# A change to a kernel

A Trainium2 kernel in raw Bass. Each change is traced through the code before it is run; then its result is given, and at the end why.

## The inputs

From the reference program:

~~~python
D_MODEL = 1024
BATCH = 1
SEQ = 512
DEPTH = 1
SSM_WIDTH = D_MODEL // 2
SSM_GROUP = 16
SSM_GROUPS = SSM_WIDTH // SSM_GROUP
SSM_STATE = 64
NSA_HEADS = 8
NSA_KV_GROUPS = 2
HEADS_PER_GROUP = NSA_HEADS // NSA_KV_GROUPS
HEAD_DIM = 64
NSA_WIDTH = NSA_HEADS * HEAD_DIM
CMP_STRIDE = 16
CMP_BLOCK = 2 * CMP_STRIDE
CMP_HIDDEN = 2 * HEAD_DIM
SEL_BLOCK = 64
SEL_TOP_K = 16
WINDOW = 512
Q_BLOCK = 128
D_FF = 4 * D_MODEL
N_MIXERS = 2
KV_WIDTH = 3 * 2 * NSA_KV_GROUPS * HEAD_DIM
IN_WIDTH = SSM_WIDTH + NSA_WIDTH + KV_WIDTH + 3 * NSA_HEADS + N_MIXERS * D_MODEL
EPS = 1e-6
NEG_INF = -1e30
FORCE_BONUS = 1e4
GRID_W = 64
CTX_LEN = 256
D_MIX = D_MODEL
ML_HEADS = 4
ML_HEAD_DIM = 128
ML_WIDTH = ML_HEADS * ML_HEAD_DIM
HG_HEADS = 4
HG_HEAD_DIM = 128
HG_WIDTH = HG_HEADS * HG_HEAD_DIM
ML_COLS = 4 * ML_WIDTH + 4 * ML_HEADS
HG_COLS = 5 * HG_WIDTH
IN_COLS = ML_COLS + HG_COLS
CONV_W = 3
D_FF_2 = 2816
ML_CHUNK = 64
HG_CHUNK = 32
N_MOD = 6
F32 = jnp.float32
def setup_inputs(seed=0):
    out = dict(first_inputs(seed))
    for name, value in second_inputs(seed + 1).items():
        if name != "x":
            out[name + "_2"] = value
    return out
def setup_inputs(seed=0):
    import zlib
    import numpy as np
    out = dict(_drawn_inputs(seed))
    spreads = {}
    factors = {'norm1_g': 6.871,
     'ssm_a_re': 200.0,
     'ssm_a_im': 67.976,
     'ssm_log_dt': 71.592,
     'ssm_b_re': 139.16,
     'ssm_b_im': 132.656,
     'ssm_c_re': 136.72,
     'ssm_c_im': 132.408,
     'ssm_b_glu': 62.05,
     'cmp_pe_k': 8.0,
     'cmp_pe_v': 2.999,
     'q_norm_g': 8.0,
     'k_norm_g': 8.0,
     'norm2_g': 3.147,
     'ctx_2': 5.391,
     'b_mod_2': 2.895,
     'norm1_w_2': 4.337,
     'mlstm_norm_w_2': 56.096,
     'hgrn_lb_logits_2': 24.356,
     'hgrn_norm_w_2': 4.666,
     'c_ctx_2': 4.317,
     'mlstm_conv_w_2': 5.318,
     'norm2_w_2': 8.0}
    for name, (base, spread) in spreads.items():
        noise = np.random.default_rng([zlib.crc32(name.encode()), seed]).standard_normal(out[name].shape)
        drawn = base * np.exp(spread * noise) if base else spread * noise
        out[name] = __import__('jax').numpy.asarray(drawn.astype(out[name].dtype))
    for name, factor in factors.items():
        out[name] = (out[name] * factor).astype(out[name].dtype)
    return out
~~~

## The kernel

This version passes the check below. Parts that the changes do not touch are left out, as marked.

~~~python
import concourse.bass as bass
# ... lines 2 to 7 stand in the diff
AX = mybir.AxisListType
ds = bass.ds
P = 128
T, C, D = 512, 256, 1024
S = C + T
TT, CT, DT = T // P, C // P, D // P
ST = CT + TT
EPS = 1e-6
GROUPS, GROUP, STATE = 32, 16, 64
STEP = P // GROUP
CHUNKS = T // STEP
UT = GROUPS * GROUP // P
HEADS, HD = 8, 64
# ... lines 21 to 24 left out
FF = 4 * D
FT = FF // P
FAR = 2.56e32
MH = 4
FF2 = 2816
F2T = FF2 // P
TAPS = 9
GRID_W, ROWS = 64, 8
# ... lines 33 to 44 left out
VEC0 = VEC["mlstm_conv_w_2"]
# ... lines 46 to 58 stand in the diff
        out[name] = at
        at += n
    return out
T0, C0 = offsets(TILES), offsets(CHUNK_OF)
BANKS, SLOTS = 4, 2
# ... lines 64 to 70 left out
TURN_B = 0.0019350051879882812
# ... lines 72 to 77 stand in the diff
LEVELS = (64, 32, 16, 8, 4, 2, 1)
# ... lines 79 to 81 left out
class Steps:
    def __init__(self, eng, sem):
        self.eng, self.sem, self.base, self.n = eng, sem, 0, 0
# ... lines 85 to 92 left out
    def enter(self, i, steps):
        self.start, self.steps = self.base + self.n, steps
        self.base, self.n = self.start + i * steps, 0
    def leave(self, rounds):
        assert self.n == self.steps, f"{self.n} steps, not {self.steps}"
        self.base, self.n = self.start + rounds * self.steps, 0
def two_block_program(nc, a, out):
    ctx = ExitStack()
# ... lines 101 to 106 stand in the diff
        mean_d = sb("mean_d", [P, P])
# ... lines 108 to 117 left out
        ffn_taps = sb("ffn_taps", [P, TAPS * 2 * F2T])
# ... lines 119 to 122 left out
        wv2 = sb("wv2", [P, HD])
# ... lines 124 to 129 stand in the diff
        rstd = sb("rstd", [P, T])
        root = sb("root", [P, 2, T])
# ... lines 132 to 137 stand in the diff
            for k in shape:
                n *= k
            v = arena[:, at:at + n]
            names = "abcd"[:len(shape)]
            if len(shape) > 1:
                v = v.rearrange(f"p ({' '.join(names)}) -> p {' '.join(names)}",
                                **{k: s for k, s in zip(names[1:], shape[1:])})
            return v
        K = 1024
# ... lines 147 to 163 left out
        AT = 8 * K + GROUPS * (STEP + 1) * GROUP
# ... lines 165 to 176 left out
        AT2 = AT + 12 * K + S5_TERMS * GROUPS + K
# ... lines 178 to 193 left out
        N = AT + 2 * K
# ... lines 195 to 198 left out
        bias = area(N + 7 * K, 2, T)
# ... lines 200 to 207 left out
        y_nsa = area(4 * K, 4, T)
# ... lines 209 to 216 stand in the diff
        ml_k = area(4 * K, MH, S)
# ... lines 218 to 220 left out
        at = 15 * K + MH * SUMS
# ... lines 222 to 239 left out
        at = W2 + CT * T + TT * T // 2 + 2 * TT * P
        y_tok = area(at, TT, P)
        squared = area(at + TT * P, TT, P)
        at = W2 + 6 * S
# ... lines 244 to 256 left out
        h_tok = area(W3 + 4 * T + S, TT, P)
# ... lines 258 to 266 stand in the diff
        def unit_tiles(u):
# ... lines 268 to 275 left out
        banks = [ctx.enter_context(nc.psum_tensor(f"bank{i}", [P, T], F32)) for i in range(8)]
        acc = banks[:BANKS]
# ... lines 278 to 283 left out
        loaded = [sem(f"chunk_loaded{i}") for i in range(SLOTS)]
        chunk_used = sem("chunk_used")
        acc_full = sem("acc_full")
# ... lines 287 to 291 left out
        rstd_ready, h_ready = sem("rstd_ready"), sem("h_ready")
# ... lines 293 to 298 left out
        silu_ready, mod_full, mod_out, mod_in, mod_flipped, mod_ready = (
            sem(n) for n in ("silu_ready", "mod_full", "mod_out", "mod_in", "mod_flipped", "mod_ready"))
        mod_stored = [sem(f"mod_stored{k}") for k in range(2)]
        kv_in, blocks_ready = sem("kv_in"), sem("blocks_ready")
        hid_full, hid_ready, kc_full, kc_sq, kc_mean, kc_ready, vc_full, vc_ready = (
            sem(n) for n in ("hid_full", "hid_ready", "kc_full", "kc_sq", "kc_mean", "kc_ready", "vc_full", "vc_ready"))
        qk_sq, qk_rstd, k_normed, k_dup = (sem(n) for n in ("qk_sq", "qk_rstd", "k_normed", "k_dup"))
# ... lines 306 to 313 stand in the diff
            sem(n) for n in ("g16_ready", "rows_in", "neg_ready", "ln_ready", "rows_ready", "max_out", "cols_ready"))
        lb_logit, lb_sig, lb_ready, same_ready, ones_ready = (
            sem(n) for n in ("lb_logit", "lb_sig", "lb_ready", "same_ready", "ones_ready"))
        z_ctx, z_ready, f_ready, logf_ready, sums_ready, sums_kept = (
            sem(n) for n in ("z_ctx", "z_ready", "f_ready", "logf_ready", "sums_ready", "sums_kept"))
        diff_ready, exp_ready, kq_ready, hg_o, hg_rstd, hg_y, hg_flipped, hg_done = (
            sem(n) for n in ("diff_ready", "exp_ready", "kq_ready", "hg_o", "hg_rstd", "hg_y", "hg_flipped", "hg_done"))
# ... lines 321 to 327 stand in the diff
            return vrows[VEC[name] - at:VEC[name] - at + n, tile, 0:src.shape[1]], src
# ... lines 329 to 337 left out
        for h in range(2):
            half = slice(h * HD, (h + 1) * HD)
# ... lines 340 to 356 left out
        small_loads = [(w_gate[:], a["w_in"][0][:, gate_at:gate_at + 3 * HEADS].rearrange("(k p) n -> p k n", p=P)),
                       (w_mgate[:], a["w_in_2"][0][:, mgate_at:mgate_at + 4 * MH].rearrange("(k p) n -> p k n", p=P)),
                       (mgate_b[:], a["mlstm_gate_b_2"].rearrange("a n -> n a")),
                       (wk2[:, 0], a["cmp_wk2"][0]), (wk2[:, 1], a["cmp_wk2"][0]), (wv2[:], a["cmp_wv2"][0])]
        CONSTS = 10 + HEADS
        def block_cols(kind):
            n = CMP_BLOCK // 2
            return blocks[kind][:].rearrange("p a n -> p (a n)")[:, 0:n * KVG * NCMP]\
                .rearrange("p (k g n) -> p k g n", k=n, g=KVG)
        block = ctx.enter_context(nc.Block())
        def full(eng, t, more=0):
            eng.wait_ge(acc_full, t + 1 + more)
        def copied(eng, t, more=0):
            eng.wait_ge(acc_out[t % BANKS], t // BANKS + 1 + more)
        def out_of(t, ins):
            ins.then_inc(acc_out[t % BANKS], 1)
        cells = iter(range(2, 24))
        def free(eng, place, n=1):
            cell = tick[:, next(cells)].unsqueeze(1)
            (eng.copy(cell, zero[:]) if eng is nc.scalar else eng.memset(cell, 0.0)).then_inc(place, n)
        def vcol(name, k=0):
# ... lines 378 to 386 stand in the diff
                dst = ring[:, n % SLOTS, 0:DT * width].rearrange("p (k n) -> p k n", n=width)
                src = w[:, at:at + width] if isinstance(at, int) else w[:, ds(at, width)]
                src = src.rearrange("(k p) n -> p k n", p=P)
                half = DT // 2
                load(n, (dst[:, :half], src[:, :half]), (dst[:, half:], src[:, half:]), **kw)
# ... lines 392 to 395 left out
            width = 2 * P
# ... lines 397 to 412 left out
            dst = ring[:, g % SLOTS, :].rearrange("p (k n) -> p k n", k=UT)
            load(g, (dst[:, 0:2], w_glu[:, 0:2]), (dst[:, 2:4], w_glu[:, 2:4]))
            gates_at = gate_at + 3 * HEADS
            with sp.Fori(0, DT) as i:
                for m, w in enumerate((a["w_proj_ssm"], a["w_proj_nsa"])):
                    n = C0["merge"] + m
                    dst = ring[:, n % SLOTS, 0:12 * P].rearrange("p (k n) -> p k n", n=P)
                    load(n, (dst[:, 0:DT], w_in[:, ds(i * P + gates_at + m * D, P)].rearrange("(k p) n -> p k n", p=P)),
                         (dst[:, DT:], w[0][:, ds(i * P, P)].rearrange("(k p) n -> p k n", p=P)), i=i, per=2)
            def whole(name, w, chunks):
                with sp.Fori(0, chunks // 2) as i:
# ... lines 424 to 433 stand in the diff
                for k in range(2):
# ... lines 435 to 445 stand in the diff
            with sp.Fori(0, MH) as i:
                for k in range(2):
                    columns(C0["ml_in"] + k, w_in2, i * P + k * MH * P, P, i=i, per=2)
            with sp.Fori(0, MH) as i:
                for k in range(2):
                    n = C0["ml_o"] + k
                    dst = ring[:, n % SLOTS, 0:DT // 2 * P].rearrange("p (k n) -> p k n", n=P)
# ... lines 453 to 468 stand in the diff
                    copied(sp, T0["final"] + 2 * t + k)
                sp.dma_start(out_v[:, t], out_tok[:, t]).then_inc(stored, 16)
            sp.wait_ge(stored, 16 * TT)
        @block.gpsimd
        def _(pool):
# ... lines 474 to 587 left out
            with pool.Fori(0, MH) as i:
# ... lines 589 to 591 left out
                for n in range(2 * TT):
# ... lines 593 to 595 left out
                    else:
# ... lines 597 to 608 stand in the diff
                if t >= BANKS:
                    pe.wait_ge(acc_out[t % BANKS], t // BANKS + more)
            def arrived(n, more=0):
                pe.wait_ge(loaded[n % SLOTS], 32 * (n // SLOTS + 1) + 32 * more)
            def slot(n, k=DT):
                return ring[:, n % SLOTS, :].rearrange("p (k n) -> p k n", k=k)
# ... lines 615 to 816 left out
            with pe.Fori(0, DT) as i:
                for m in range(2):
# ... lines 819 to 821 left out
                    for j, (at, kt, src) in enumerate(((0, DT, hT), (DT, 4, (y_ssm, y_nsa)[m]))):
                        t = T0["merge"] + 2 * m + j
                        claim(t, i)
                        for k in range(kt):
                            ins = pe.matmul(acc[t % BANKS][:], w[:, at + k, :], src[:, k, :], start=k == 0, stop=k == kt - 1)
                            if j == 0 and k == 0:
                                ins.then_inc(chunk_used, 1)
                        ins.then_inc(acc_full, 1)
            def looped(name, src, rounds):
                with pe.Fori(0, rounds) as i:
                    for k in range(2):
                        linear(T0[name] + 2 * k, C0[name] + k, src, i=i, tile_rounds=1, slot_rounds=1)
# ... lines 834 to 858 stand in the diff
            pe.wait_ge(ctx_in, 16)
# ... lines 860 to 993 left out
            with pe.Fori(0, MH) as i:
# ... lines 995 to 1028 left out
                ins.then_inc(acc_full, 1)
            for b in range(MH * 8 - 4, MH * 8):
                copied(pe, T0["ml"] + b)
# ... lines 1032 to 1065 stand in the diff
                for k in range(2):
                    b = T0["final"] + 2 * t + k
                    claim(b)
                    for c in range(4):
                        ins = flip(acc[b % BANKS][:, c * P:(c + 1) * P], hT[:, 4 * k + c, t * P:(t + 1) * P])
                    ins.then_inc(acc_full, 1)
        @block.scalar
        def _(sc):
# ... lines 1074 to 1195 left out
            with sc.Fori(0, KVG) as gi:
                def exps(n):
# ... lines 1198 to 1203 left out
                    for m in range(2):
                        ins = sc.activation(prob[:, n % 2, m, 0:w], score[:, n % 2, m, 0:w], ACT.Exp,
                                            bias=st[:, 4 + m:5 + m], accum_out=st[:, 7 + m:8 + m])
                    ins.then_inc(prob_ready, 1)
                exps(0)
                for n in range(QUERIES):
# ... lines 1210 to 1214 left out
                        sc.wait_ge(o_full, gi * QUERIES + n - 1)
# ... lines 1216 to 1221 stand in the diff
                  .then_inc(gelu_done, 1)
# ... lines 1223 to 1227 left out
            for m in range(UT):
                t = T0["glu"] + m
                full(sc, t)
                out_of(t, sc.activation(yT[:, m].rearrange("p s j -> p (s j)"), acc[t % BANKS][:], ACT.Sigmoid,
                                        bias=vcol("ssm_b_glu", m)))
            with sc.Fori(0, DT) as i:
                sc.wait_ge(merged_ready, i + 1)
                for m in range(2):
# ... lines 1236 to 1251 stand in the diff
            for c in range(4):
# ... lines 1253 to 1264 left out
            def shifted(dst, shift, col, scaled):
                for c in range(DT):
                    sc.wait_ge(h_scaled, scaled + c + 1)
                    sc.activation(dst[:, c, :], dst[:, c, :], ACT.Identity, bias=mod[:, shift * DT + c, col:col + 1])\
                      .then_inc(h_ready, 1)
# ... lines 1270 to 1402 left out
            with sc.Fori(0, MH) as i:
# ... lines 1404 to 1416 left out
                for b in range(TT):
                    sc.wait_ge(ml_h, TT * i + b + 1)
                    last = step.mark(sc.activation(squared[:, b, :], h_tok[:, b, :], ACT.Square,
                                                   accum_out=stat2[:, 0, TT + b:TT + b + 1]))
                step.wait(last)
# ... lines 1422 to 1444 stand in the diff
            inverse_root(rstd[:], stat[:]).then_inc(rstd_ready, 1)
# ... lines 1446 to 1451 left out
        def _(ve):
            step = Steps(ve, dve_step)
            def product(out, x, y):
                return ve.tensor_tensor(out, x, y, ALU.mult)
# ... lines 1456 to 1490 left out
            def norm(gain, start):
                ve.wait_ge(rstd_ready, start + 1)
                for c in range(DT):
                    ve.scalar_tensor_tensor(hT[:, c, :], xT[:, c, :], vcol(gain, c), rstd[:], ALU.mult, ALU.mult)\
                      .then_inc(h_ready, 1)
# ... lines 1496 to 1727 left out
            def residual(name, rounds, gain=None):
                with ve.Fori(0, rounds) as i:
                    for k in range(4):
                        t = T0[name] + k
                        full(ve, t, 4 * i)
                        x = xT[:, ds(4 * i + k, 1), :].rearrange("p a n -> p (a n)")
                        if gain is None:
                            out_of(t, ve.tensor_tensor(x, acc[t % BANKS][:], x, ALU.add))
                        else:
                            out_of(t, ve.scalar_tensor_tensor(x, acc[t % BANKS][:], mod[:, ds(gain * DT + k + 4 * i, 1), 0],
                                                              x, ALU.mult, ALU.add))
            def residual_done(name):
# ... lines 1740 to 1756 stand in the diff
            ve.wait_ge(lb_sig, 2)
# ... lines 1758 to 1763 left out
            for k, (name, scale, col) in enumerate((("norm1_w_2", 1, 0), ("norm1_w_2", 1, 1), ("norm2_w_2", 4, 0))):
                last = step.mark(ve.scalar_tensor_tensor(amod[:, k], mod[:, scale * DT:(scale + 1) * DT, col], 1.0,
                                                         vec[:, VEC[name]:VEC[name] + DT], ALU.add, ALU.mult))
            step.wait(last)
            def scaled(dst, src, gain, r):
                for c in range(DT):
                    ve.scalar_tensor_tensor(dst[:, c, :], src[:, c, :], amod[:, gain, c:c + 1], r, ALU.mult, ALU.mult)\
                      .then_inc(h_scaled, 1)
# ... lines 1772 to 1904 left out
            with ve.Fori(0, MH) as i:
# ... lines 1906 to 1952 left out
                out_of(t + 7, ve.scalar_tensor_tensor(ml_q[:, ds(i, 1), :], acc[(t + 7) % BANKS][:].unsqueeze(1),
                                                      vec[:, ds(i + VEC["mlstm_norm_w_2"], 1)], o_sig.unsqueeze(1),
                                                      ALU.mult, ALU.mult))
# ... lines 1956 to 1975 stand in the diff
# ... lines 1976 to 1997 left out
~~~

## The check

Each version is built for the chip and then run in the instruction-level simulator with its race detector on. The run must end, and the outputs must be finite and agree with the reference within bounds. A version can fail by a data race, a semaphore race, a deadlock, NaN or inf, wrong values, a read of memory that it has not written, or a refusal by the build. The simulator fills memory that was never written with NaN and refuses most reads of bytes that still belong to an earlier tile.

## Change 1, to the kernel above

~~~diff
--- before.py
+++ after.py
@@ -2,6 +2,7 @@
 from concourse import mybir
 from contextlib import ExitStack
 F32 = mybir.dt.float32
+F32R = mybir.dt.float32r
 U8 = mybir.dt.uint8
 ACT = mybir.ActivationFunctionType
 ALU = mybir.AluOpType
@@ -46,13 +47,13 @@
 VEC1 = VEC["pe"]
 TILES = (("params", 4), ("x", DT), ("u", UT), ("q", 4), ("kernel", 8), ("bt", 8), ("kv", 6), ("gates", 1),
          ("state", 4), ("v_tok", 2), ("qk_norm", 6), ("y", 4), ("o_nsa", 4), ("glu", UT), ("merge", 32),
-         ("out1", DT), ("up1", FT), ("down1", DT),
+         ("out1", DT), ("up1_0", FT // 2), ("down1_0", DT), ("up1_1", FT // 2), ("down1_1", DT),
          ("ctx", 4), ("gate_rows", 2), ("v2", 12), ("gate_cols", 1), ("hg_in", 16), ("hg", 64), ("ml", 32),
-         ("out2", DT), ("up2", 2 * F2T), ("down2", DT), ("final", 8))
+         ("out2", DT), ("up2_0", 24), ("down2_0", DT), ("up2_1", 20), ("down2_1", DT), ("final", 8))
 CHUNK_OF = (("u", 2), ("q", 2), ("kv", 3), ("mod0", 8), ("cmp", 2), ("mod1", 8), ("mod2", 8), ("glu", 1),
             ("merge", 16), ("out1", 4),
-            ("up1", 16), ("down1", 16), ("v2", 4), ("hg_in", 8), ("ml_in", 8),
-            ("ml_o", 8), ("out2", 4), ("up2", F2T), ("down2", 16))
+            ("up1_0", 8), ("down1_0", 8), ("up1_1", 8), ("down1_1", 8), ("v2", 4), ("hg_in", 8), ("ml_in", 8),
+            ("ml_o", 8), ("out2", 4), ("up2_0", 12), ("down2_0", 8), ("up2_1", 10), ("down2_1", 8))
 def offsets(plan):
     at, out = 0, {}
     for name, n in plan:
@@ -72,6 +73,10 @@
 TURN_C = TWO_PI - TURN_A - TURN_B
 ROUND = 12582912.0
 ATT_STEPS = 136
+SPLITS1 = 32
+SPLIT0 = {name: C0[name] - C0["up1_0"] for name in ("up1_0", "down1_0", "up1_1", "down1_1")}
+SPLIT0.update((name, C0[name] - C0["up2_0"] + SPLITS1) for name in ("up2_0", "down2_0", "up2_1", "down2_1"))
+F2_HALF = (12, 10)
 SEGS = (P + 1) * ST
 SUMS = 2 * SEGS + 16
 PRE_F, SUF_B, PRE_B, CTX_F = (2 * SEGS + k for k in (0, 4, 8, 10))
@@ -101,6 +106,9 @@
     with ctx:
         def sb(name, shape, dt=F32):
             return ctx.enter_context(nc.sbuf_tensor(name, shape, dt))
+        def parts(**shapes):
+            with ExitStack() as shared:
+                return [shared.enter_context(nc.sbuf_tensor(name, [P, *shape], F32R)) for name, shape in shapes.items()]
         def sem(name):
             return ctx.enter_context(nc.semaphore(name))
         ident = sb("ident", [P, P])
@@ -124,6 +132,7 @@
         mod = sb("mod", [P, NMOD * DT, 2])
         silu_c = sb("silu_c", [P, DT, 2])
         xT = sb("xT", [P, DT, T])
+        hT_hi, = parts(hT_hi=(DT, T))
         hT = sb("hT", [P, DT, T])
         ring = sb("ring", [P, SLOTS, DT * 2 * P])
         sq = sb("sq", [P, 2, T])
@@ -132,6 +141,8 @@
         tick = sb("tick", [P, 24])
         zero = sb("zero", [P, 1])
         same = sb("same", [P, len(LEVELS), P], U8)
+        act_hi, act_lo, h_lo, w_hi, w_lo = parts(act_hi=(FT // 2, T), act_lo=(FT // 2, T), h_lo=(DT, T),
+                                                 w_hi=(SLOTS, DT * 2 * P), w_lo=(SLOTS, DT * 2 * P))
         arena = sb("arena", [P, ARENA])
         def area(at, *shape):
             n = 1
@@ -209,8 +220,12 @@
         merged = area(N, DT, T)
         sig = area(N + 4 * K, 2, T)
         prod = area(N + 5 * K, 2, 2, T)
-        act = area(0, FT, T)
-        relu = area(AT2, 4, T)
+        act_high = area(0, FT // 2, T)
+        h_new = area(8 * K, DT, T)
+        w_high = area(FT * T + DT * T, SLOTS, DT * 2 * P)
+        assert FT * T + DT * T + 2 * SLOTS * DT * 2 * P == 28 * K
+        relu = area(28 * K, 2, T)
+        relu2 = root
         ml_q = area(0, MH, T)
         hg_g = area(2 * K, MH, T)
         y_all = area(0, 2 * MH, T)
@@ -258,9 +273,9 @@
         weight = area(W3 + 5 * T + S, 2, ST, T)
         assert W3 + 5 * T + S + 2 * ST * T <= 15 * K + MH * SUMS
         causal = area(W2, 2, P)
-        act2 = area(0, F2T, T)
-        raw = area(11 * K, 4, T)
-        conv = area(13 * K, 4, T)
+        raw = area(28 * K, 4, T)
+        conv = area(30 * K, 4, T)
+        gated = area(32 * K, 2, T)
         out_tok = area(0, TT, D)
         sums_v = sums[:, :, 0:2 * SEGS].rearrange("p h (d a n) -> p h d a n", d=2, a=ST)
         ek, eq, eq_b = sq, root, rstd
@@ -306,8 +321,10 @@
         qn_ready, score_full, cscore_full, score_ready, prob_ready, cprob_ready = (
             sem(n) for n in ("qn_ready", "score_full", "cscore_full", "score_ready", "prob_ready", "cprob_ready"))
         pt_full, pt_out, cpt_out, o_full, o_ready = (sem(n) for n in ("pt_full", "pt_out", "cpt_out", "o_full", "o_ready"))
-        merged_ready, x1_ready, relu_ready, act_ready = (
-            sem(n) for n in ("merged_ready", "x1_ready", "relu_ready", "act_ready"))
+        merged_ready, x1_ready, act_hi_ready, act_ready = (
+            sem(n) for n in ("merged_ready", "x1_ready", "act_hi_ready", "act_ready"))
+        h_new_ready, h_hi_ready = sem("h_new_ready"), sem("h_hi_ready")
+        hi_ready, split_ready, split_used = sem("hi_ready"), sem("split_ready"), sem("split_used")
         stored = sem("stored")
         ctx_in, h_scaled = sem("ctx_in"), sem("h_scaled")
         g16_ready, rows_in, neg_ready, ln_ready, rows_ready, max_out, cols_ready = (
@@ -321,7 +338,8 @@
         max_in, qk_conv, qk_ready, gap_ready, w_ready, p_ready, p_masked, ml_o, ml_h, ml_rstd, ml_y = (
             sem(n) for n in ("max_in", "qk_conv", "qk_ready", "gap_ready", "w_ready", "p_ready", "p_masked", "ml_o",
                              "ml_h", "ml_rstd", "ml_y"))
-        conv_ready, silu2_ready, act2_ready = (sem(n) for n in ("conv_ready", "silu2_ready", "act2_ready"))
+        conv_ready, silu2_ready, gated_ready, gated_hi_ready, act2_ready = (
+            sem(n) for n in ("conv_ready", "silu2_ready", "gated_ready", "gated_hi_ready", "act2_ready"))
         out_ready = sem("out_ready")
         def rows(at, name, src, tile=0):
             n = src.shape[0]
@@ -378,9 +396,12 @@
             return vec[:, VEC[name] + k:VEC[name] + k + 1]
         @block.sync
         def _(sp):
-            def load(n, *pairs, i=0, per=0):
-                if n >= SLOTS or per:
-                    sp.wait_ge(chunk_used, n - SLOTS + 1 + i * per)
+            skipped = [0]
+            def load(n, *pairs, i=0, per=0, split=None):
+                if split is not None:
+                    sp.wait_ge(split_ready, split + 1 + i * per)
+                elif n >= SLOTS or per:
+                    sp.wait_ge(chunk_used, n - SLOTS + 1 - skipped[0] + i * per)
                 for dst, src in pairs:
                     sp.dma_start(dst, src).then_inc(loaded[n % SLOTS], 16)
             def columns(n, w, at, width, **kw):
@@ -424,10 +445,21 @@
                     for k in range(2):
                         columns(C0[name] + k, w, i * (2 * width) + k * width, width, i=i, per=2)
             whole("out1", a["w_out"][0], 4)
-            whole("up1", a["w_up"][0], 16)
-            with sp.Fori(0, 4) as i:
-                for k in range(4):
-                    columns(C0["down1"] + k, a["w_down"][0][k * D:(k + 1) * D, :], i * width, width, i=i, per=4)
+            for h in range(2):
+                n, q = C0[f"up1_{h}"], SPLIT0[f"up1_{h}"]
+                w = a["w_up"][0][:, h * FF // 2:(h + 1) * FF // 2]
+                if h == 0:
+                    for k in range(2):
+                        columns(n + k, w, k * width, width)
+                with sp.Fori(1 - h, 4) as i:
+                    for k in range(2):
+                        columns(n + k, w, i * (2 * width) + k * width, width, i=i, per=2, split=q + k - 2)
+                n, q = C0[f"down1_{h}"], SPLIT0[f"down1_{h}"]
+                with sp.Fori(0, 2) as i:
+                    for k in range(4):
+                        w = a["w_down"][0][h * FF // 2 + k % 2 * D:h * FF // 2 + (k % 2 + 1) * D, :]
+                        columns(n + k, w, i * (2 * width) + k // 2 * width, width, i=i, per=4, split=q + k - 2)
+            skipped[0] += SPLITS1 - 1
             w_in2 = a["w_in_2"][0]
             hg_at = mgate_at + 4 * MH
             for m, at in enumerate((hg_at + 3 * MH * P, 2 * MH * P)):
@@ -435,11 +467,12 @@
                     n = C0["v2"] + 2 * m + k
                     dst = ring[:, n % SLOTS, :].rearrange("p (k n) -> p k n", k=DT // 2)
                     src = w_in2[k * D // 2:(k + 1) * D // 2, at:at + MH * P].rearrange("(k p) n -> p k n", p=P)
-                    load(n, (dst[:, 0:2], src[:, 0:2]), (dst[:, 2:4], src[:, 2:4]))
-            def pairs(n, w, ats, i, per):
+                    load(n, (dst[:, 0:2], src[:, 0:2]), (dst[:, 2:4], src[:, 2:4]),
+                         split=SPLITS1 - SLOTS + k if m == 0 else None)
+            def pairs(n, w, ats, i, per, split=None):
                 dst = ring[:, n % SLOTS, :].rearrange("p (m k n) -> p m k n", m=2, k=DT)
                 load(n, *[(dst[:, m], w[:, ds(at, P)].rearrange("(k p) n -> p k n", p=P)) for m, at in enumerate(ats)],
-                     i=i, per=per)
+                     i=i, per=per, split=split)
             with sp.Fori(0, MH) as i:
                 for k, (m0, m1) in enumerate(((0, 1), (2, 4))):
                     pairs(C0["hg_in"] + k, w_in2, [i * P + hg_at + m * MH * P for m in (m0, m1)], i, 2)
@@ -453,16 +486,27 @@
                     src = w_in2[k * D // 2:(k + 1) * D // 2, ds(i * P + 3 * MH * P, P)].rearrange("(k p) n -> p k n", p=P)
                     load(n, (dst[:, 0:2], src[:, 0:2]), (dst[:, 2:4], src[:, 2:4]), i=i, per=2)
             whole("out2", a["w_out_2"][0], 4)
-            with sp.Fori(0, F2T // 2) as i:
-                for k in range(2):
-                    pairs(C0["up2"] + k, a["w_up_2"][0], [i * (2 * P) + k * P + m * FF2 for m in range(2)], i, 2)
-            with sp.Fori(0, 2) as i:
-                for k in range(8):
-                    n, kt = C0["down2"] + k, F2T // 2
-                    dst = ring[:, n % SLOTS, 0:kt * P].rearrange("p (k n) -> p k n", n=P)
-                    src = a["w_down_2"][0][k % 2 * kt * P:(k % 2 + 1) * kt * P, ds(i * (4 * P) + k // 2 * P, P)]
-                    src = src.rearrange("(k p) n -> p k n", p=P)
-                    load(n, (dst[:, 0:6], src[:, 0:6]), (dst[:, 6:kt], src[:, 6:kt]), i=i, per=8)
+            for h, width2 in enumerate(F2_HALF):
+                n, q = C0[f"up2_{h}"], SPLIT0[f"up2_{h}"]
+                def up(i, k, **kw):
+                    at = h * F2_HALF[0] * P + k * P
+                    pairs(n + k, a["w_up_2"][0], [i * (2 * P) + at + m * FF2 for m in range(2)], i, 2, **kw)
+                if h == 0:
+                    with sp.Fori(0, 1) as i:
+                        for k in range(2):
+                            up(i, k)
+                with sp.Fori(1 - h, width2 // 2) as i:
+                    for k in range(2):
+                        up(i, k, split=q + k - 2)
+                n, q = C0[f"down2_{h}"], SPLIT0[f"down2_{h}"]
+                rows2 = slice(h * F2_HALF[0] * P, (h * F2_HALF[0] + width2) * P)
+                with sp.Fori(0, 2) as i:
+                    for k in range(4):
+                        dst = ring[:, (n + k) % SLOTS, 0:width2 * P].rearrange("p (k n) -> p k n", n=P)
+                        src = a["w_down_2"][0][rows2, ds(i * (4 * P) + k * P, P)].rearrange("(k p) n -> p k n", p=P)
+                        half = width2 // 2
+                        load(n + k, (dst[:, :half], src[:, :half]), (dst[:, half:], src[:, half:]), i=i, per=4,
+                             split=q + k - 2)
             out_v = out[0].rearrange("(t p) c -> p t c", p=P)
             for t in range(TT):
                 for k in range(2):
@@ -597,12 +641,48 @@
                         copied(pool, T0["ml"] + 1 + CT + b, 2 * i)
                     w = weight[:, d, CT + b, b * P:(b + 1) * P]
                     pool.tensor_tensor(w, w, causal[:, d], ALU.mult).then_inc(p_masked, 1)
-            free(pool, act2_ready, 2)
-            with pool.Fori(0, F2T // 2) as i:
-                for j in range(2):
-                    pool.wait_ge(silu2_ready, 2 * i + j + 1)
-                    pool.tensor_tensor(act2[:, ds(2 * i + j, 1), :], conv[:, 2 * j].unsqueeze(1),
-                                       conv[:, 2 * j + 1].unsqueeze(1), ALU.mult).then_inc(act2_ready, 1)
+            def low(n, q, more=0):
+                pool.wait_ge(hi_ready, q + 1 + more)
+                pool.tensor_tensor(w_lo[:, n % SLOTS, :], ring[:, n % SLOTS, :], w_high[:, n % SLOTS, :], ALU.subtract)\
+                    .then_inc(split_ready, 1)
+            for k in range(2):
+                low(C0["up2_0"] + k, SPLITS1 + k)
+            for h, width2 in enumerate(F2_HALF):
+                n, q = C0[f"up2_{h}"], SPLIT0[f"up2_{h}"]
+                done = h * F2_HALF[0]
+                def gate(i, j):
+                    pool.wait_ge(silu2_ready, done + 2 * i + j + 1)
+                    pool.tensor_tensor(gated[:, j], conv[:, 2 * j], conv[:, 2 * j + 1], ALU.mult).then_inc(gated_ready, 1)
+                def gated_low(i, j):
+                    pool.wait_ge(gated_hi_ready, done + 2 * i + j + 1)
+                    pool.tensor_tensor(act_lo[:, ds(2 * i + j, 1), :], gated[:, j].unsqueeze(1),
+                                       act_high[:, ds(2 * i + j, 1), :], ALU.subtract).then_inc(act2_ready, 1)
+                def round_(i, first):
+                    low(n + 2, q + 2, 2 * i)
+                    if not first:
+                        gated_low(i - 1, 0)
+                        gate(i - 1, 1)
+                    low(n + 3, q + 3, 2 * i)
+                    if not first:
+                        gated_low(i - 1, 1)
+                    gate(i, 0)
+                last = width2 // 2 - 1
+                with pool.Fori(0, 1) as i:
+                    round_(i, True)
+                with pool.Fori(1, last + 1) as i:
+                    round_(i, False)
+                with pool.Fori(last, last + 1) as i:
+                    gated_low(i, 0)
+                    gate(i, 1)
+                    gated_low(i, 1)
+                n, q = C0[f"down2_{h}"], SPLIT0[f"down2_{h}"]
+                if h == 0:
+                    with pool.Fori(0, 2) as i:
+                        for k in range(2, 6):
+                            low(n + k, q + k, 4 * i)
+                else:
+                    for k in range(2, 8):
+                        low(n + k, q + k)
         @block.tensor
         def _(pe):
             def claim(t, more=0):
@@ -834,25 +914,38 @@
             pe.wait_ge(merged_ready, DT + 1)
             looped("out1", merged, 2)
             mean_square(DT + 6, DT, T)
-            pe.wait_ge(h_ready, 2 * DT)
-            looped("up1", hT, 8)
-            pe.wait_ge(act_ready, FT + 4)
-            with pe.Fori(0, 2) as i:
-                for mp in range(2):
+            def product(out, w, x, n, more, q, start, stop):
+                for k, cols in w:
+                    for m, (u, v) in enumerate(((w_hi, x[0]), (w_hi, x[1]), (w_lo, x[0]))):
+                        ins = pe.matmul(out, u[:, n % SLOTS, cols], v[:, k, :],
+                                        start=start and k == w[0][0] and m == 0, stop=stop and k == w[-1][0] and m == 2)
+                        if q and k == w[0][0] and m == 0:
+                            ins.then_inc(split_used, 1)
+                return ins
+            for h in range(2):
+                n, q, t = C0[f"up1_{h}"], SPLIT0[f"up1_{h}"], T0[f"up1_{h}"]
+                with pe.Fori(0, 4) as i:
+                    for c in range(2):
+                        pe.wait_ge(split_ready, q + c + 1 + 2 * i)
+                        for m in range(2):
+                            b = t + 2 * c + m
+                            claim(b, i)
+                            if h == 0 and c == 0 and m == 0:
+                                pe.wait_ge(h_ready, 2 * DT)
+                            w = [(k, slice((2 * k + m) * P, (2 * k + m + 1) * P)) for k in range(DT)]
+                            product(acc[b % BANKS][:], w, (hT_hi, h_lo), n + c, i, m == 0, True, True).then_inc(acc_full, 1)
+                n, q, t = C0[f"down1_{h}"], SPLIT0[f"down1_{h}"], T0[f"down1_{h}"]
+                pe.wait_ge(act_ready, 2 + (h + 1) * FT // 2)
+                with pe.Fori(0, 2) as i:
                     for c in range(4):
-                        n = C0["down1"] + 4 * mp + c
-                        arrived(n, 4 * i)
-                        w = slot(n)
+                        pe.wait_ge(split_ready, q + c + 1 + 4 * i)
                         for m in range(2):
-                            t = T0["down1"] + 2 * mp + m
-                            if c == 0:
-                                claim(t, i)
-                            for k in range(DT):
-                                ins = pe.matmul(acc[t % BANKS][:], w[:, k, m * P:(m + 1) * P], act[:, c * DT + k, :],
-                                                start=c == 0 and k == 0, stop=c == 3 and k == DT - 1)
-                                if m == 0 and k == 0:
-                                    ins.then_inc(chunk_used, 1)
-                            if c == 3:
+                            b = t + c // 2 * 2 + m
+                            if c % 2 == 0:
+                                claim(b, i)
+                            w = [(k + c % 2 * DT, slice((2 * k + m) * P, (2 * k + m + 1) * P)) for k in range(DT)]
+                            ins = product(acc[b % BANKS][:], w, (act_hi, act_lo), n + c, i, m == 0, c % 2 == 0, c % 2 == 1)
+                            if c % 2:
                                 ins.then_inc(acc_full, 1)
             pe.wait_ge(mod_in, 16)
             flip(mod_banks[0][:, 0:2 * NMOD * DT], mod_back[0:2 * NMOD * DT], 2 * NMOD * DT).then_inc(mod_flipped, 1)
@@ -1032,34 +1125,24 @@
             looped("out2", y_all, 2)
             mean_square(norms + 2 * DT, 4 * DT, T)
             pe.wait_ge(h_ready, 5 * DT)
-            with pe.Fori(0, F2T // 2) as i:
-                for j in range(2):
-                    n = C0["up2"] + j
-                    arrived(n, i)
-                    w = ring[:, n % SLOTS, :].rearrange("p (m k n) -> p m k n", m=2, k=DT)
-                    for m in range(2):
-                        t = T0["up2"] + 2 * j + m
-                        claim(t, i)
-                        for k in range(DT):
-                            ins = pe.matmul(acc[t % BANKS][:], w[:, m, k, :], hT[:, k, :], start=k == 0, stop=k == DT - 1)
-                            if m == 0 and k == 0:
-                                ins.then_inc(chunk_used, 1)
-                        ins.then_inc(acc_full, 1)
-            pe.wait_ge(act2_ready, F2T + 2)
-            with pe.Fori(0, 2) as i:
-                for m in range(4):
-                    t = T0["down2"] + m
-                    claim(t, i)
+            for h, width2 in enumerate(F2_HALF):
+                n, q, t = C0[f"up2_{h}"], SPLIT0[f"up2_{h}"], T0[f"up2_{h}"]
+                with pe.Fori(0, width2 // 2) as i:
                     for c in range(2):
-                        n, kt = C0["down2"] + 2 * m + c, F2T // 2
-                        arrived(n, 4 * i)
-                        w = ring[:, n % SLOTS, 0:kt * P].rearrange("p (k n) -> p k n", n=P)
-                        for k in range(kt):
-                            ins = pe.matmul(acc[t % BANKS][:], w[:, k, :], act2[:, c * kt + k, :],
-                                            start=c == 0 and k == 0, stop=c == 1 and k == kt - 1)
-                            if k == 0:
-                                ins.then_inc(chunk_used, 1)
-                    ins.then_inc(acc_full, 1)
+                        pe.wait_ge(split_ready, q + c + 1 + 2 * i)
+                        for m in range(2):
+                            b = t + 2 * c + m
+                            claim(b, i)
+                            w = [(k, slice((m * DT + k) * P, (m * DT + k + 1) * P)) for k in range(DT)]
+                            product(acc[b % BANKS][:], w, (hT_hi, h_lo), n + c, i, m == 0, True, True).then_inc(acc_full, 1)
+                n, q, t = C0[f"down2_{h}"], SPLIT0[f"down2_{h}"], T0[f"down2_{h}"]
+                pe.wait_ge(act2_ready, h * F2_HALF[0] + width2)
+                with pe.Fori(0, 2) as i:
+                    for c in range(4):
+                        pe.wait_ge(split_ready, q + c + 1 + 4 * i)
+                        claim(t + c, i)
+                        w = [(k, slice(k * P, (k + 1) * P)) for k in range(width2)]
+                        product(acc[(t + c) % BANKS][:], w, (act_hi, act_lo), n + c, i, True, True, True).then_inc(acc_full, 1)
             mean_square(norms + 3 * DT, 5 * DT, T)
             pe.wait_ge(out_ready, DT)
             for t in range(TT):
@@ -1216,6 +1299,8 @@
                     sc.copy(cprobT[0:NCMP, n % 2, :], banks[3][0:NCMP, 0:P])
                     sc.copy(probT[:, n % 2, 1, 0:w], banks[6][:, 0:w]).then_inc(pt_out, 1)
                 sc.wait_ge(o_full, gi * QUERIES + QUERIES)
+            for k in range(2):
+                sc.wait_ge(mod_stored[k], 16 + 16 * 12)
             for m in range(UT):
                 sc.wait_ge(y_sum, m + 1)
                 sc.activation(gelu_y[:, m, :].rearrange("p (j s) -> p s j", s=STEP), yT[:, m], ACT.Gelu_apprx_tanh)\
@@ -1236,16 +1321,41 @@
                     t = T0["merge"] + 2 * m
                     full(sc, t, 4 * i)
                     out_of(t, sc.activation(sig[:, m, :], acc[t % BANKS][:], ACT.Sigmoid))
+            def high(n, q, more=0, slots=0, free=False):
+                sc.wait_ge(loaded[n % SLOTS], 32 * (n // SLOTS + 1) + 32 * slots)
+                if not free:
+                    sc.wait_ge(split_used, q + more)
+                sc.copy(w_hi[:, n % SLOTS, :], ring[:, n % SLOTS, :]).then_inc(hi_ready, 1)
+            sc.wait_ge(merged_ready, DT + 1)
+            high(C0["up1_0"], 0, free=True)
             sc.wait_ge(x1_ready, 1)
             squares(xT, T, DT)
             sc.wait_ge(sq_used, 2 * DT)
             inverse_root(rstd[:], stat[:]).then_inc(rstd_ready, 1)
-            with sc.Fori(0, FT // 4) as i:
-                sc.wait_ge(act_ready, 4 * i + 4)
-                for k in range(4):
-                    t = T0["up1"] + k
-                    full(sc, t, 4 * i)
-                    out_of(t, sc.activation(relu[:, k, :], acc[t % BANKS][:], ACT.Relu))
+            for c in range(DT):
+                sc.wait_ge(h_new_ready, c + 1)
+                sc.copy(hT_hi[:, c, :], h_new[:, c, :]).then_inc(h_hi_ready, 1)
+            high(C0["up1_0"] + 1, 1, free=True)
+            for h in range(2):
+                n, q, t = C0[f"up1_{h}"], SPLIT0[f"up1_{h}"], T0[f"up1_{h}"]
+                with sc.Fori(0, 4) as i:
+                    for k in range(4):
+                        full(sc, t + k, 4 * i)
+                        sc.wait_ge(act_ready, 4 * i + FT // 2 * h + k + 1)
+                        out_of(t + k, sc.activation(relu[:, k % 2, :], acc[(t + k) % BANKS][:], ACT.Relu))
+                        copied(sc, t + k, i)
+                        sc.activation(act_hi[:, ds(4 * i + k, 1), :], relu[:, k % 2, :].unsqueeze(1), ACT.Square)\
+                          .then_inc(act_hi_ready, 1)
+                        if k % 2:
+                            high(n + 2 + k // 2, q + 2 + k // 2, 2 * i, i, free=True)
+                n, q = C0[f"down1_{h}"], SPLIT0[f"down1_{h}"]
+                if h == 0:
+                    with sc.Fori(0, 2) as i:
+                        for k in range(2, 6):
+                            high(n + k, q + k, 4 * i, 2 * i)
+                else:
+                    for k in range(2, 8):
+                        high(n + k, q + k)
             sc.wait_ge(lb_logit, 1)
             sc.activation(lb[:, 0], lb[:, 2], ACT.Sigmoid, scale=-1.0).then_inc(lb_sig, 1)
             sc.activation(lb[:, 1], lb[:, 2], ACT.Sigmoid).then_inc(lb_sig, 1)
@@ -1422,23 +1532,64 @@
                 step(sc.activation(stat2[:, 1, TT:], stat2[:, 0, TT:], ACT.Ln, scale=1.0 / P, bias=eps[:]))
                 sc.activation(stat2[:, 2, TT:], stat2[:, 1, TT:], ACT.Exp, scale=-0.5).then_inc(ml_rstd, 1)
                 step.leave(MH)
+            full(sc, T0["out2"])
+            high(C0["up2_0"], SPLITS1, free=True)
             sc.wait_ge(x1_ready, 3)
             squares(xT, T, 4 * DT)
             sc.wait_ge(sq_used, 5 * DT)
             inverse_root(rstd[:], stat[:]).then_inc(rstd_ready, 1)
-            shifted(hT, 3, 0, 2 * DT)
-            with sc.Fori(0, F2T // 2) as i:
-                sc.wait_ge(act2_ready, 2 * i + 2)
-                for k in range(4):
-                    t = T0["up2"] + k
-                    full(sc, t, 4 * i)
-                    sc.wait_ge(conv_ready, 4 * i + k + 1)
-                    sc.copy(raw[:, k], acc[t % BANKS][:])
-                    centre = ffn_taps[:, ds(i * 2 + TAPS // 2 * 2 * F2T + k % 2 * F2T + k // 2, 1)]
-                    out_of(t, sc.mul(conv[:, k], acc[t % BANKS][:], centre))
-                for j in range(2):
-                    sc.wait_ge(conv_ready, 4 * i + 4 + 2 * j + 2)
+            high(C0["up2_0"] + 1, SPLITS1 + 1, free=True)
+            for c in range(DT):
+                sc.wait_ge(h_scaled, 2 * DT + c + 1)
+                step(sc.activation(h_new[:, c, :], h_new[:, c, :], ACT.Identity, bias=mod[:, 3 * DT + c, 0:1]))
+                sc.copy(hT_hi[:, c, :], h_new[:, c, :]).then_inc(h_hi_ready, 1)
+            for h, width2 in enumerate(F2_HALF):
+                n, q, t = C0[f"up2_{h}"], SPLIT0[f"up2_{h}"], T0[f"up2_{h}"]
+                done = h * F2_HALF[0]
+                def copies(i, j, later):
+                    for k in (2 * j, 2 * j + 1):
+                        b = t + k
+                        full(sc, b, 4 * i)
+                        sc.wait_ge(conv_ready, 2 * done + 4 * i + k + 1)
+                        sc.copy(raw[:, k], acc[b % BANKS][:])
+                        if later:
+                            sc.wait_ge(gated_ready, done + 2 * i + j - 1)
+                        centre = TAPS // 2 * 2 * F2T + k % 2 * F2T + j + done
+                        out_of(b, sc.mul(conv[:, k], acc[b % BANKS][:], ffn_taps[:, ds(i * 2 + centre, 1)]))
+                def silu(i, j):
+                    sc.wait_ge(conv_ready, 4 + 2 * done + 4 * i + 2 * j + 2)
                     sc.activation(conv[:, 2 * j], conv[:, 2 * j], ACT.Silu).then_inc(silu2_ready, 1)
+                def gated_high(i, j):
+                    sc.wait_ge(gated_ready, done + 2 * i + j + 1)
+                    sc.copy(act_hi[:, ds(2 * i + j, 1), :], gated[:, j].unsqueeze(1)).then_inc(gated_hi_ready, 1)
+                def round_(i, first):
+                    copies(i, 0, h or not first)
+                    high(n + 2, q + 2, 2 * i, i, free=True)
+                    if not first:
+                        gated_high(i - 1, 0)
+                        silu(i - 1, 1)
+                    copies(i, 1, h or not first)
+                    high(n + 3, q + 3, 2 * i, i, free=True)
+                    if not first:
+                        gated_high(i - 1, 1)
+                    silu(i, 0)
+                last = width2 // 2 - 1
+                with sc.Fori(0, 1) as i:
+                    round_(i, True)
+                with sc.Fori(1, last + 1) as i:
+                    round_(i, False)
+                with sc.Fori(last, last + 1) as i:
+                    gated_high(i, 0)
+                    silu(i, 1)
+                    gated_high(i, 1)
+                n, q = C0[f"down2_{h}"], SPLIT0[f"down2_{h}"]
+                if h == 0:
+                    with sc.Fori(0, 2) as i:
+                        for k in range(2, 6):
+                            high(n + k, q + k, 4 * i, 2 * i)
+                else:
+                    for k in range(2, 8):
+                        high(n + k, q + k)
             sc.wait_ge(x1_ready, 4)
             squares(xT, T, 5 * DT)
             sc.wait_ge(sq_used, 6 * DT)
@@ -1740,17 +1891,58 @@
                 for k in range(BANKS):
                     copied(ve, T0[name] + DT - BANKS + k)
                 ve.memset(tick[:, 1:2], 0.0).then_inc(x1_ready, 1)
+            def low(n, q, more=0):
+                ve.wait_ge(hi_ready, q + 1 + more)
+                ve.tensor_tensor(w_lo[:, n % SLOTS, :], ring[:, n % SLOTS, :], w_high[:, n % SLOTS, :], ALU.subtract)\
+                  .then_inc(split_ready, 1)
             residual("out1", 2)
             residual_done("out1")
-            norm("norm2_g", 1)
-            free(ve, act_ready, 4)
-            with ve.Fori(0, FT // 4) as i:
-                for k in range(4):
-                    copied(ve, T0["up1"] + k, i)
-                    r = relu[:, k, :].unsqueeze(1)
-                    product(act[:, ds(4 * i + k, 1), :], r, r).then_inc(act_ready, 1)
-            residual("down1", 2)
-            residual_done("down1")
+            free(ve, chunk_used)
+            low(C0["up1_0"], 0)
+            ve.wait_ge(rstd_ready, 2)
+            for c in range(DT):
+                ve.scalar_tensor_tensor(h_new[:, c, :], xT[:, c, :], vcol("norm2_g", c), rstd[:], ALU.mult, ALU.mult)\
+                  .then_inc(h_new_ready, 1)
+            for c in range(DT):
+                ve.wait_ge(h_hi_ready, c + 1)
+                ve.tensor_tensor(h_lo[:, c, :], h_new[:, c, :], hT[:, c, :], ALU.subtract).then_inc(h_ready, 1)
+            low(C0["up1_0"] + 1, 1)
+            free(ve, act_ready, 2)
+            for h in range(2):
+                n, q, t = C0[f"up1_{h}"], SPLIT0[f"up1_{h}"], T0[f"up1_{h}"]
+                with ve.Fori(0, 4) as i:
+                    step.enter(i, 4)
+                    for k in range(4):
+                        copied(ve, t + k, i)
+                        step(product(relu2[:, k % 2, :], relu[:, k % 2, :], relu[:, k % 2, :]))
+                        ve.wait_ge(act_hi_ready, FT // 2 * h + 4 * i + k + 1)
+                        ve.tensor_tensor(act_lo[:, ds(4 * i + k, 1), :], relu2[:, k % 2, :].unsqueeze(1),
+                                         act_high[:, ds(4 * i + k, 1), :], ALU.subtract).then_inc(act_ready, 1)
+                        if k % 2:
+                            low(n + 2 + k // 2, q + 2 + k // 2, 2 * i)
+                    step.leave(4)
+                n, q, t = C0[f"down1_{h}"], SPLIT0[f"down1_{h}"], T0[f"down1_{h}"]
+                def round_(i, splits):
+                    for m in range(2):
+                        for k in range(2 * m, 2 * m + 2):
+                            if k + 2 < splits:
+                                low(n + 2 + k, q + 2 + k, 4 * i)
+                        for k in range(2 * m, 2 * m + 2):
+                            full(ve, t + k, 4 * i)
+                            x = xT[:, ds(4 * i + k, 1), :]
+                            out_of(t + k, ve.tensor_tensor(x, acc[(t + k) % BANKS][:].unsqueeze(1), x, ALU.add))
+                if h == 0:
+                    with ve.Fori(0, 2) as i:
+                        round_(i, 8)
+                else:
+                    with ve.Fori(0, 1) as i:
+                        round_(i, 8)
+                    with ve.Fori(1, 2) as i:
+                        round_(i, 4)
+                if h == 0:
+                    for k in range(BANKS):
+                        copied(ve, t + DT - BANKS + k)
+            residual_done("down1_1")
             logits = vec[:, VEC["hgrn_lb_logits_2"]:VEC["hgrn_lb_logits_2"] + 4 * MH]\
                 .rearrange("p (d l h) -> p d l h", d=2, l=2)
             ve.tensor_tensor(lb[:, 2], logits[:, :, 1], logits[:, :, 0], ALU.subtract).then_inc(lb_logit, 1)
@@ -1956,20 +2148,30 @@
                 step.leave(MH)
             residual("out2", 2, 2)
             residual_done("out2")
+            free(ve, chunk_used)
             ve.wait_ge(rstd_ready, 5)
-            scaled(hT, xT, 2, rstd[:])
+            scaled(h_new, xT, 2, rstd[:])
+            for c in range(DT):
+                ve.wait_ge(h_hi_ready, DT + c + 1)
+                ve.tensor_tensor(h_lo[:, c, :], h_new[:, c, :], hT[:, c, :], ALU.subtract).then_inc(h_ready, 1)
             free(ve, conv_ready, 4)
-            with ve.Fori(0, F2T // 2) as i:
-                step.enter(i, 4 * (TAPS - 2))
-                for j in range(2):
-                    for m in range(2):
-                        copied(ve, T0["up2"] + 2 * j + m, i)
-                    convolve([(conv[:, 2 * j + m], raw[:, 2 * j + m], ROWS,
-                               lambda k, m=m: ffn_taps[:, ds(i * 2 + k * 2 * F2T + m * F2T + j, 1)], 0) for m in range(2)],
-                             conv_ready)
-                step.leave(F2T // 2)
-            residual("down2", 2, 5)
-            residual_done("down2")
+            for h, width2 in enumerate(F2_HALF):
+                t = T0[f"up2_{h}"]
+                with ve.Fori(0, width2 // 2) as i:
+                    step.enter(i, 4 * (TAPS - 2))
+                    for j in range(2):
+                        for m in range(2):
+                            copied(ve, t + 2 * j + m, i)
+                        at = [m * F2T + h * F2_HALF[0] + j for m in range(2)]
+                        convolve([(conv[:, 2 * j + m], raw[:, 2 * j + m], ROWS,
+                                   lambda k, m=m: ffn_taps[:, ds(i * 2 + k * 2 * F2T + at[m], 1)], 0) for m in range(2)],
+                                 conv_ready)
+                    step.leave(width2 // 2)
+                residual(f"down2_{h}", 2, 5)
+                if h == 0:
+                    for k in range(BANKS):
+                        copied(ve, T0["down2_0"] + DT - BANKS + k)
+            residual_done("down2_1")
             ve.wait_ge(rstd_ready, 6)
             for c in range(DT):
                 ve.scalar_tensor_tensor(hT[:, c, :], xT[:, c, :], vcol("final_norm_w_2", c), rstd[:], ALU.mult, ALU.mult)\
~~~

### Trace

1. Hunks in order. F32R is added. TILES and CHUNK_OF split up1/down1 and up2/down2 into halves. SPLIT0, SPLITS1 and F2_HALF number the split chunks. `parts` allocates F32R tensors and releases them on return: hT_hi before hT, five more before arena. Areas act_high, h_new, w_high, relu, raw, conv and gated move. Semaphores act_hi_ready, h_new_ready, h_hi_ready, hi_ready, split_ready, split_used, gated_ready and gated_hi_ready appear. Sync loads gain `split` and `skipped`. Pool, PE, ACT and DVE FFN loops are rewritten into three-product matmuls. ACT gains a wait on mod_stored.

2. Do the aliases coincide? `return` leaves the `with ExitStack()`, so the next allocation can take the same bytes. In elements after arena's base: act_hi 16*512 is 0..8K, act_lo 8K..16K, h_lo 16K..20K, w_hi 2*2048 is 20K..24K, w_lo 24K..28K. act_high is area(0), w_high is FT*T + DT*T = 20K, and the assert gives 28K. h_new at 8K..12K lies in act_lo. Every view agrees if the allocator reuses a released address, which the printed lines assume. ARENA's value is left out, so gated's end at 33K cannot be compared with it.

3. Is 20K..22K free when ACT runs `high(C0["up1_0"], 0, free=True)`? N = 12800+2048 = 14848, so merged is 14848..18944, sig ends at 19968 and prod at 22016, inside w_hi slot 0. The copy waits `merged_ready, DT + 1`, the same value PE uses before out1, so prod is finished. PE still reads merged, which w_hi does not touch. h_lo does touch merged, but DVE writes it after `residual_done("out1")`.

4. chunk_used. up1_0 starts at 2+2+3+8+2+8+8+1+16+4 = 54. The load of 54 waits 53 and the load of 55 waits 54. The passing waits of n-1 are safe if the count equals the index of the chunk just started; the first chunk's line is left out. Under that reading out1 ends with 53, and `free(ve, chunk_used)` supplies 54 after the last out1 tile is full, so 52 and 53 are finished. The split block then adds none. v2 starts at 86; chunk 88 waits 88-1-31 = 56, reached with the increment on 87, at the last token tile. The skip of 31 closes this. In block two the same holds for up2_0 at 118 and 119, with the second `free(ve, chunk_used)`.

5. split_ready counts in block one. DVE does low 0 and 1, then the up1_0 loop 2..9, down1_0 rounds q+2..q+5 with 4*i (10..17), up1_1 18..25, down1_1 round zero 26..29, and `round_(i, 4)` 30 and 31. ACT's high list is 0, 1, 2..9, 10..17, 18..25, 26..31. They match at 32. Sync's v2 waits split_ready 31 and 32. The ring slot is reloaded only after both ACT and DVE have read it, because low waits hi_ready first.

6. Can `high(..., free=True)` overwrite w_hi under PE? At k = 1 it follows `full(sc, t + 1, 4*i)`; both tiles of c = 0 are then finished, and chunk n+2+2i uses that slot. At k = 3 the same holds for slot 1. In down1 the wait is `split_used, q + more`: for chunk 10 it is 10, so chunk 9's first matmul has completed. The Trainium skill says matmuls complete in program order, so chunk 8 is done. w_lo follows hi_ready, hence the same guard.

7. Does down1 block itself? DVE low(10) needs chunk 9 started, which has split_ready 10. low(11) needs chunk 10 started, which claims the last two banks, copied in the preceding loop. DVE then drains tiles 0 and 1. low(13) needs chunk 12 started, which claims banks just drained. At i = 1, low(17) needs up1_1's chunk 16 started; its bank was drained at m = 0. No cycle.

8. Activations in block one. Tile j waits act_ready j+1 with credit 2, so tile j-2 was consumed before relu[k%2] is rewritten. DVE reads relu after `copied`, puts `step` after the square, and waits act_hi_ready 16h+4i+k+1. There are 4 steps per trip, matching `step.enter(i, 4)`. PE waits 18, then 34. In up1_1, act_hi is rewritten after a full tile of up1_1, behind down1_0's matmuls. relu2 is root: DVE has waited rstd_ready 2, and ACT's next path passes `lb_logit`, issued behind it by DVE.

9. h_new. DVE writes it, ACT rounds into hT_hi, DVE waits h_hi_ready c+1 and reads h_new and hT. Then h_ready reaches 2*DT. In block one act_lo overwrites h_new only from later DVE instructions, each behind the `step` wait after its square, which covers DVE's own reads of h_new, with ACT's reads covered by h_hi_ready. In block two the Identity is wrapped in `step`, and DVE waits DT+c+1.

10. Block two numbers: bases 32, 44, 52 and 62, total 70. Pool and ACT do 32, 33, then six rounds 34..45, then 46..53, then five rounds 54..63, then 64..69. Down chunks fill only 1536 or 1280 of 2048 columns, yet the whole slot is copied; the tail holds earlier weights, finite and ordered.

11. Gating. copies(i,j) waits gated_ready done+2i+j-1: at i=1, j=0 it is 1, gate(0,0). At h=1, i=0, j=0 it is 11, and gate(5,0) is the eleventh. conv_ready 24h+4i+k+1 with credit 4 frees raw[k]. Cycle check at i=1: ACT copies(1,0) needs gate(0,0), which Pool issues after low(n+3) and silu(0,0), both earlier on ACT. copies(1,1) needs gate(0,1), which needs low(n+4), gated_high(0,0) and silu(0,1), all earlier. Middle trip i=3 has the same shape. The tail does high, silu, high against low, gate, low. Pool's read of its own gated output goes through gated_ready and gated_hi_ready, which covers the Q7 warning. PE waits act2_ready 12 and 22, matching the increments without the removed credit.

12. Operands: both matmul inputs are F32R, written by ACT, DVE or Pool in that dtype; the split products drop only low times low. Pool touches only SBUF. Taps index: centre + 2i equals the old index for tile 12+2i+j. T0 lengths 24, 8, 20, 8 keep bank rounds of four.

13. Is `mod_stored[k], 16 + 16 * 12` reachable? Twenty-four mod chunks give twelve stores per k, 192; 208 needs one credit of 16. The storing lines are left out, so this stays open, as does the cell count in `iter(range(2, 24))`, which grows by one net.

14. split_ready gets increments from DVE, then Pool. Pool's first waits hi_ready 33, which ACT issues after out2's first full tile, long after DVE's last. chunk_used from DVE follows PE's last increment through acc_full. Neither makes a wait ambiguous.

15. Weighing: no printed line yields a fault. The riskiest new access is ACT rewriting w_hi while PE streams it; `full(sc, t + k, 4 * i)` and `split_used` close it. The residual danger is the hidden mod_stored credit (a hang) or the hidden ARENA and cell limits (a refusal). The forecast is that the version passes.

Verdict before the run: it passes the check (chance of passing: 75 in 100).

### Result

The version read memory that it had not written, or went out of bounds.

~~~text
RuntimeError: Attempt to read data for sbuf tensor arena (id: 41) accessed memory that's potentially conflicting with
  - w_hi (line 111, 
~~~

## Trying a fix

The message, cut after `w_hi (line 111,`, reports a read through `arena` of bytes still held by `w_hi`. `w_high` is `area(FT * T + DT * T, SLOTS, DT * 2 * P)`, elements 20K..24K, the bytes of `w_hi`. ACT's `high` writes them by the name `w_hi`; DVE's `low` then reads them as `w_high` after `hi_ready`. The semaphore orders the two, but ownership stays with the tensor last written. The change's line `w_high = area(...)` set it off. `act_high` over `act_hi`, and `hT` over `hT_hi` in both `h_lo` loops, repeat the slip. Each subtraction must read the tensor that was written. Binding both high names to their owners mends every Pool and DVE use; an `arena` copy would lose the F32R matmul operand.

~~~diff
--- before.py
+++ after.py
@@ -221,7 +221,7 @@
         sig = area(N + 4 * K, 2, T)
         prod = area(N + 5 * K, 2, 2, T)
-        act_high = area(0, FT // 2, T)
+        act_high = act_hi
         h_new = area(8 * K, DT, T)
-        w_high = area(FT * T + DT * T, SLOTS, DT * 2 * P)
+        w_high = w_hi
         assert FT * T + DT * T + 2 * SLOTS * DT * 2 * P == 28 * K
         relu = area(28 * K, 2, T)
@@ -1906,5 +1906,5 @@
             for c in range(DT):
                 ve.wait_ge(h_hi_ready, c + 1)
-                ve.tensor_tensor(h_lo[:, c, :], h_new[:, c, :], hT[:, c, :], ALU.subtract).then_inc(h_ready, 1)
+                ve.tensor_tensor(h_lo[:, c, :], h_new[:, c, :], hT_hi[:, c, :], ALU.subtract).then_inc(h_ready, 1)
             low(C0["up1_0"] + 1, 1)
             free(ve, act_ready, 2)
@@ -2154,5 +2154,5 @@
             for c in range(DT):
                 ve.wait_ge(h_hi_ready, DT + c + 1)
-                ve.tensor_tensor(h_lo[:, c, :], h_new[:, c, :], hT[:, c, :], ALU.subtract).then_inc(h_ready, 1)
+                ve.tensor_tensor(h_lo[:, c, :], h_new[:, c, :], hT_hi[:, c, :], ALU.subtract).then_inc(h_ready, 1)
             free(ve, conv_ready, 4)
             for h, width2 in enumerate(F2_HALF):
~~~

Every rounded part is now read through the tensor that its writer names, so those reads meet no foreign owner. Addresses, allocation totals, instruction counts and semaphore counts are unchanged. The new risk is a DVE or Pool subtraction with one F32 and one F32R input, which the build may refuse. Faults after the first `low`, such as a count in the later halves, may still appear. Passing is more likely than not. Chance of passing: 66 in 100.

The patched version passed the check.

The run confirms that reads by the written tensor's name satisfy the check, and that the build takes F32 with F32R inputs; it was not run on a chip. Addresses, instruction counts and order are unchanged, and only the name and declared dtype of one input of each subtraction differ, so the patch only quieted the check, giving up nothing. No run tested the `act_high` and `hT` edits alone. `w_high` is read only in `low`, and only that edit touches the bytes of `w_hi`, so the refused read is in a `low`; the cut message does not show which call. "would lose the F32R matmul operand" is false: `w_hi` could stay the operand beside a copy.

## Why change 1 failed

The rule that decides is the check's own: most reads of bytes that still belong to another tensor are refused. Order does not help, because ownership goes by the name of the last write. The rule comes from the stated check and the message.

Before the change the printed FFN lines wrote and read each intermediate under one name, `act` and `hT` among them, and had no second name for a rounded part.

On a chip (not run) the read would return the bytes ACT wrote, after the same semaphore wait. By the printed code only the checker objects.

The trace in hindsight. Step 2 has the addresses right but stopped too early. It asked whether the aliases coincide and found that "Every view agrees if the allocator reuses a released address". It did not ask whether equal addresses make the read legal, while the check's own sentence refuses most reads of bytes that still belong to an earlier tile. Tracing one slot by name, from ACT's copy to the subtraction, would have shown that no arena write comes between them.

Step 5 paired each `low` with `hi_ready`, and step 9 noted that DVE reads `hT` after ACT writes `hT_hi`. Both settled order and never asked which name owned the bytes. Step 12 checked dtypes of the matmul operands but not the tensors behind the subtraction's inputs. Step 15 then said that no printed line yields a fault, which is false, and named a hang or a refusal of the hidden limits as the residual danger. The patched version passed with every count unchanged, so the `mod_stored` wait that step 13 left open is met and the cell and ARENA limits hold. The split counts in steps 5 and 10 hold on recount.

To carry over. When a change gives the same SBUF bytes two tensor names, list for every read the name under which those bytes were last written. Under this check a semaphore and an equal address do not permit most reads through the other name; a read through the tensor last written there does not meet this refusal.
